# A change to a kernel

A Trainium2 kernel in raw Bass. Each change is traced through the code before it is run; then its result is given, and at the end why.

## The inputs

From the reference program:

~~~python
D_MODEL = 2048
BATCH = 1
SEQ = 256
DEPTH = 1
CHUNK = 64
HEAD_DIM = 64
HA = 16
KVA = 2
GA = HA // KVA
WINDOW = 128
WIN_PREV = WINDOW // CHUNK - 1
HB = 16
BAND_PREV = 8
REL_CLIP = 256
REL_TABLE = REL_CLIP + CHUNK
T5_BUCKETS = 32
T5_MAX_DISTANCE = 64
QA_W = HA * HEAD_DIM
KVA_W = KVA * HEAD_DIM
QB_W = HB * HEAD_DIM
SPLITS = [QA_W, QA_W + KVA_W, QA_W + 2 * KVA_W, QA_W + 2 * KVA_W + QB_W,
          QA_W + 2 * KVA_W + 2 * QB_W, QA_W + 2 * KVA_W + 3 * QB_W,
          QA_W + 2 * KVA_W + 3 * QB_W + D_MODEL]
IN_W = QA_W + 2 * KVA_W + 3 * QB_W + 2 * D_MODEL
N_EXPERTS = 16
N_GROUPS = 4
EPG = N_EXPERTS // N_GROUPS
TOP_K = 2
D_FF = D_MODEL // 2
PLE_DIM = 256
ALPHA = (2.0 * DEPTH) ** 0.25
BETA = (8.0 * DEPTH) ** -0.25
LN_EPS = 1e-5
NEG_INF = -1e30
kernel_name = "hybrid_chunk_causal_gated_moe_block"
~~~

The reference program's inputs, by name, type and shape:

~~~text
x: float32 [1, 256, 2048]
p: float32 [1, 1, 256, 256]
w_in: float32 [1, 2048, 8448]
w_pa: float32 [1, 1024, 2048]
w_pb: float32 [1, 1024, 2048]
w_o: float32 [1, 2048, 2048]
attn_sinks: float32 [1, 16]
relb_table: float32 [1, 320, 16]
ln1_g: float32 [1, 2048]
ln1_b: float32 [1, 2048]
w_router: float32 [2048, 16]
b_router: float32 [16]
w1: float32 [1, 16, 2048, 1024]
w3: float32 [1, 16, 2048, 1024]
w2: float32 [1, 16, 1024, 2048]
w_ple: float32 [1, 256, 2048]
w_ple_gate: float32 [1, 2048, 2048]
ln2_g: float32 [1, 2048]
ln2_b: float32 [1, 2048]
t5_table: float32 [32, 16]
~~~

## The kernel

This version passes the check below. Parts that the changes do not touch are left out, as marked.

~~~python
from contextlib import ExitStack
import concourse.bass as bass
from concourse import mybir
import numpy as np
F32 = mybir.dt.float32
F32R = mybir.dt.float32r
I32 = mybir.dt.int32
ALU = mybir.AluOpType
ACT = mybir.ActivationFunctionType
AX = mybir.AxisListType
P = 128
SEQ, D, FF, PLE = 256, 2048, 1024, 256
CHUNK, HD, HA, KVA, HB = 64, 64, 16, 2, 16
REL_CLIP, REL_TABLE = 256, 320
T5_BUCKETS, T5_MAX_DISTANCE = 32, 64
NE, NG, EPG = 16, 4, 4
# ... lines 17 to 20 left out
TT = SEQ // P
KT = D // P
PANEL = 512
NP_ = D // PANEL
# ... lines 25 to 30 left out
RING = 6
CW = 2048
N_KVA, N_Q, N_V, N_G, N_M, N_PLE, N_O = 2, 24, 8, 32, 16, 2, 16
N_PG = 4 * NP_
K_KVA = 0
K_Q = K_KVA + N_KVA
K_V = K_Q + N_Q
K_G = K_V + N_V
K_M = K_G + N_G
K_O = K_M + N_M
# ... lines 41 to 50 left out
UNIT = CW // 4
UBUF = 4
def first_at(u):
    return 2 * u + max(0, u - PG_AHEAD)
SLOTS = 64
# ... lines 56 to 58 left out
P_KVA, P_Q, P_V, P_G, P_M, P_O, P_PLE = 1, 2, 8, 10, 18, 26, 30
# ... lines 60 to 76 left out
def build(nc, x, p, w_in, w_pa, w_pb, w_o, attn_sinks, relb_table, ln1_g, ln1_b, w_router, b_router,
          w1, w3, w2, w_ple, w_ple_gate, ln2_g, ln2_b, t5_table, square, bucket, out):
    with ExitStack() as ctx:
        def sb(name, shape, dt=F32):
            return ctx.enter_context(nc.sbuf_tensor(name, shape, dt))
        def sem(name):
            return ctx.enter_context(nc.semaphore(name))
        ring = sb("ring", [P, RING, CW])
        X = sb("X", [P, TT, D])
        XH = sb("XH", [P, KT, SEQ], F32R)
        XL = sb("XL", [P, KT, SEQ], F32R)
        WH = sb("WH", [P, UBUF, UNIT], F32R)
        WL = sb("WL", [P, UBUF, UNIT], F32R)
        biasB = sb("biasB", [P, HB, SEQ])
        QKT = sb("QKT", [P, 24, SEQ])
        KA = sb("KA", [P, KVA, SEQ])
        VA = sb("VA", [P, TT, KVA * HD])
        VB = sb("VB", [P, TT, HB * HD])
        gates = sb("gates", [P, 2, KT, SEQ])
        S = sb("S", [P, 2, 2, SEQ])
        PT = sb("PT", [P, 2, 4, P])
        ident = sb("ident", [P, P])
        tri = sb("tri", [P, P])
        WR2 = sb("WR2", [P, KT, 2, NE], F32R)
# ... lines 101 to 103 left out
        posm = sb("posm", [P, TT, ECOLS])
        wsel = sb("wsel", [P, TT, ECOLS])
# ... lines 106 to 109 left out
        stats = sb("stats", [P, TT, NP_, 6])
        mv = sb("mv", [P, TT, 2])
        rstd = sb("rstd", [P, TT])
        shift = sb("shift", [P, TT])
        epst = sb("epst", [P, 1])
        n_more_t = sb("n_more_t", [1, 1], I32)
        biasA = X[:, :, :].rearrange("q t d -> q (t d)").rearrange("q (h k) -> q h k", h=HA)
        acc = biasB[:, :, :].rearrange("q h k -> q (h k)").rearrange("q (t d) -> q t d", t=TT)
        ple = QKT[:, 0:16, :].rearrange("q a b -> q (a b)").rearrange("q (t d) -> q t d", t=TT)
# ... lines 119 to 124 stand in the diff
        vecB = gates[0:HB, 0, 0:2, :].rearrange("h a b -> h (a b)")[:, 0:VEC]
        slots = VA[:, 0, 0:SLOTS]
        pnat = S[:, 0, :, :]
        g1 = VB[:, :, :].rearrange("q t d -> q (t d)")
        b1 = QKT[:, 16:24, :].rearrange("q a b -> q (a b)")
        g2, b2 = g1, b1
        rt = gates[:, 1, 8, :]
        sig = gates[:, 1, 9:13, :].rearrange("q a b -> q (a b)").rearrange("q (t n) -> q t n", t=TT)
        XG = gates[:, 0, 0:8, :].rearrange("q a b -> q (a b)").rearrange("q (k s) -> q k s", k=KT)
        Y = gates[:, 0, 8:16, :].rearrange("q a b -> q (a b)")
        HS = gates[:, 1, 0:4, :].rearrange("q a b -> q (a b)")
        HT = gates[:, 1, 4:8, :].rearrange("q a b -> q (a b)").rearrange("q (k s) -> q k s", k=FF // P)
        CT = gates[:, 1, 13, :]
        OH = gates[:, 1, 14, :].rearrange("q (t e s) -> q t e s", t=TT, e=2)
        OHW = gates[:, 1, 15, :].rearrange("q (t e s) -> q t e s", t=TT, e=2)
        ones = PT[:, 1, 0, :]
# ... lines 141 to 145 left out
        r_m, r_s, r_w = rt[:, 224:226], rt[:, 226:228], rt[:, 228:230]
        r_c, r_c3 = rt[:, 230:231], rt[:, 231:234]
        PS = ctx.enter_context(nc.psum_tensor("PS", [P, 8, 512], F32))
        B_LOGIT, B_PT, B_Y = 4, 6, 7
        B_H1, B_H3, B_Y4 = 0, 2, 4
        scratch = nc.dram_tensor("bias_vectors", [HA + HB, VEC], F32, kind="Internal").ap()
        weights_in = [sem(f"weights_in{s}") for s in range(RING)]
        weights_used = sem("weights_used")
        wh_ready, wl_ready = sem("wh_ready"), sem("wl_ready")
        units_used = sem("units_used")
        hi_ready, lo_ready = sem("hi_ready"), sem("lo_ready")
        x_in = sem("x_in")
        const_in = sem("const_in")
        table_in = sem("table_in")
        small_in = sem("small_in")
        vec_ready = sem("vec_ready")
        vec_out = sem("vec_out")
        bias_in = sem("bias_in")
        bias_masked = sem("bias_masked")
        sink_ready = sem("sink_ready")
# ... lines 166 to 171 stand in the diff
        pt_ps, pt_ready, y_ps, y_ready = sem("pt_ps"), sem("pt_ready"), sem("y_ps"), sem("y_ready")
        gate_sig, merged = sem("gate_sig"), sem("merged")
        p_in, p_ps = sem("p_in"), sem("p_ps")
        ln_in = sem("ln_in")
        ln2_in = sem("ln2_in")
        var_ready, std_ready, shift_ready = sem("var_ready"), sem("std_ready"), sem("shift_ready")
        scaled, gained = sem("scaled"), sem("gained")
        x1_pool, x1_dve = sem("x1_pool"), sem("x1_dve")
        wr_hi, wr_lo = sem("wr_hi"), sem("wr_lo")
        ple_added = sem("ple_added")
        router_ps, rmax_ready, rexp_ready, mask_ready, pos_ps, routed = (
            sem("router_ps"), sem("rmax_ready"), sem("rexp_ready"), sem("mask_ready"), sem("pos_ps"), sem("routed"))
        sig_ready, acc_written = sem("sig_ready"), sem("acc_written")
        onehot_ready, gathered, xg_act, xg_dve = sem("onehot_ready"), sem("gathered"), sem("xg_act"), sem("xg_dve")
        silu_ready, h_ready, y_act, y_dve = sem("silu_ready"), sem("h_ready"), sem("y_act"), sem("y_dve")
        ht_ps, ht_act, ht_dve = sem("ht_ps"), sem("ht_act"), sem("ht_dve")
        spread_ready, ct_ps, ct_ready = sem("spread_ready"), sem("ct_ps"), sem("ct_ready")
        sum_ps = sem("sum_ps")
        out_pool, out_dve, out_done = sem("out_pool"), sem("out_dve"), sem("out_done")
# ... lines 191 to 193 left out
        def piece(r, t, h):
            return r[:, t, h * (D // 2):(h + 1) * (D // 2)]
# ... lines 196 to 199 left out
        H_Y, H_M, H_P, H_X1 = 8, 12, 16, 17
# ... lines 201 to 205 left out
        def _(sp):
            def load(k, src, width):
                if k >= RING:
                    last, count = released[k - RING]
                    sp.wait_ge(last, count)
                sp.dma_start(slot_kn(k, width), src).then_inc(weights_in[k % RING], 16)
            released = [(wl_ready, 4 * (k + 1)) for k in range(K_MOE)]
            for u in range(UPS):
                released += [(weights_used, 2 * u + 1), (weights_used, 2 * u + 2)]
                if u >= PG_AHEAD:
                    released.append((wl_ready, 4 * (K_PG + u + 1)))
# ... lines 217 to 224 stand in the diff
            for c0 in (C_QA, C_QA + PANEL, C_QB, C_QB + PANEL, C_KB, C_KB + PANEL, C_VB, C_VB + PANEL,
                       *(C_GA + PANEL * j for j in range(2 * NP_))):
                for q in range(4):
                    load(k, rows(w_in[0], 4 * q, 4, c0, PANEL), PANEL)
                    k += 1
            for j in range(NP_):
                for w in (w_pa, w_pb):
# ... lines 232 to 234 left out
            for j in range(NP_):
# ... lines 236 to 243 left out
            def expert_chunk(pair, c):
# ... lines 245 to 248 left out
                return w2[0][expert, P * q:P * (q + 1), :].rearrange("e (k p) n -> p (e k) n", p=P), D
# ... lines 250 to 259 left out
            def pair_loads(pair, i):
                for c in range(PAIR):
                    src, width = expert_chunk(pair, c)
                    sp.wait_ge(weights_used, i * PAIR + (PAIR + c - RING + 1))
                    sp.dma_start(slot_kn(K_LOOP + c, width), src).then_inc(weights_in[(K_LOOP + c) % RING], 16)
            with sp.Fori(0, NPAIR - 1) as i:
                pair_loads(i + 1, i)
            sp.wait_ge(routed, 1)
            n_more = sp.value_load(n_more_t[0:1, 0:1], min_val=NPAIR - 1, max_val=NPAIR * MAXPASS - 1)
            with sp.If(n_more > NPAIR - 1):
                with sp.Fori(NPAIR - 1, n_more, NPAIR) as i:
                    with sp.Fori(0, NPAIR) as pair:
                        pair_loads(pair, i + pair)
        @block.gpsimd
        def _(pool):
# ... lines 275 to 279 left out
            for g in range(4):
                band = bass.AP(tensor=scratch.tensor, offset=8 * g * VEC, ap=[[1, P], [VEC, 8], [1, SEQ]])
                pool.dma_start((biasA, biasB)[g // 2][:, 8 * (g % 2):8 * (g % 2) + 8, :], band).then_inc(bias_in, 16)
            for s in range(32):
                kt = s % 2 + 1
                pool.wait_ge(rden_ready, s + 1)
                for sub in range(2):
                    last = pool.tensor_scalar(S[:, s % 2, sub, 0:kt * P], S[:, s % 2, sub, 0:kt * P],
                                              rden[:, s % 2, sub:sub + 1], None, ALU.mult)
                last.then_inc(probs_ready, 1)
            def layer_norm_bias(r, n, pieces, b, done):
                for i in range(0, len(pieces), 2):
                    t, h = pieces[i]
                    pool.wait_ge(gained, 4 * n + i + 1)
                    pool.tensor_tensor(piece(r, t, h), piece(r, t, h), b[:, h * (D // 2):(h + 1) * (D // 2)], ALU.add).then_inc(done, 1)
            layer_norm_bias(X, 0, PIECES1, b1, x1_pool)
            for n in range(4 * K_PG + 4, 4 * K_MOE):
                pool.wait_ge(wh_ready, n + 1)
                pool.tensor_tensor(WL[:, n % UBUF, :], slot(n // 4)[:, UNIT * (n % 4):UNIT * (n % 4) + UNIT],
                                   WH[:, n % UBUF, :].bitcast(F32), ALU.subtract).then_inc(wl_ready, 1)
            layer_norm_bias(acc, 1, PIECES2, b2, out_pool)
        @block.scalar
        def _(act):
            act.dma_start(ident[:, :], square[:, 0:P]).then_inc(const_in, 16)
# ... lines 304 to 311 left out
            def split_hi(d, q, k=None, body=None):
# ... lines 313 to 318 left out
                if n >= UBUF:
                    act.wait_ge(units_used, n - UBUF + 1 if body is None else body * (4 * more) + (n - UBUF + 1))
                act.copy(WH[:, n % UBUF, :], slot(k)[:, UNIT * q:UNIT * q + UNIT]).then_inc(wh_ready, 1)
            def split_chunk(d, body=None):
                for q in range(4):
                    split_hi(d, q, body=body)
            def transposed_hi(first, groups, banks):
                for g in groups:
                    act.wait_ge(xt_ps, first + g + 1)
                    act.copy(XH[:, 2 * g:2 * g + 2, :].rearrange("q a b -> q (a b)"), PS[:, g % banks, :]).then_inc(hi_ready, 1)
            transposed_hi(0, range(8), 8)
            for c in range(N_KVA + 1):
                split_chunk(K_KVA + c)
            act.wait_ge(units_used, 4 * K_Q)
            for kv in range(KVA):
                for half in range(2):
                    last = act.copy(KA[HD * half:HD * half + HD, kv, :], PS[HD * kv:HD * kv + HD, 2 * P_KVA, 0:SEQ])
                last.then_inc(ev_act, 1)
            with act.Fori(0, N_Q // (4 * LOOP_PANELS)) as body:
                for j in range(LOOP_PANELS):
                    for c in range(1, 5):
                        split_chunk(K_Q + 4 * j + c, body)
                    act.wait_ge(units_used, body * (16 * LOOP_PANELS) + 4 * (K_Q + 4 * j + 4))
                    bank = body * 2 if j % 2 == 0 else body * -2 + 2
                    act.copy(QKT[:, bass.ds(body * (4 * LOOP_PANELS) + 4 * j, 2), :].rearrange("q a b -> q (a b)"),
                             PS[:, bass.ds(bank, 1), :].rearrange("q a b -> q (a b)")).then_inc(ev_act, 1)
            for j in range(2):
                for c in range(1, 5):
                    split_chunk(K_V + 4 * j + c)
                act.wait_ge(units_used, 4 * (K_V + 4 * j + 4))
                act.copy(VB[:, 0, PANEL * j:PANEL * (j + 1)], PS[:, 2 * ((P_V + j) % 2), :]).then_inc(ev_act, 1)
            def exps(s):
                act.wait_ge(max_ready, s + 1)
                kt = s % 2 + 1
                for sub in range(2):
                    last = act.activation(S[:, s % 2, sub, 0:kt * P], S[:, s % 2, sub, 0:kt * P], ACT.Exp,
                                          bias=nmax[:, s % 2, sub:sub + 1], accum_out=esum[:, s % 2, sub:sub + 1])
                if s < 16:
                    last = act.activation(esink[:, s % 2, :], esink[:, s % 2, :], ACT.Exp)
                last.then_inc(exp_ready, 1)
            def pt_copy(s):
                act.wait_ge(pt_ps, s + 1)
                kt = s % 2 + 1
                act.copy(PT[:, s % 2, 0:2 * kt, :].rearrange("q a b -> q (a b)"),
                         PS[:, B_PT, 0:2 * kt * P]).then_inc(pt_ready, 1)
            def gate_copy(j):
# ... lines 365 to 370 stand in the diff
                exps(s)
                split_hi(K_G + s + 1, 0)
                if s % 4 == 0 and s >= 4:
                    gate_copy(s // 4 - 1)
                for q in range(1, 4):
                    split_hi(K_G + s + 1, q)
# ... lines 377 to 390 stand in the diff
            act.dma_start(pnat, p[0, 0].rearrange("(t q) c -> q t c", q=P)).then_inc(p_in, 16)
            act.dma_start(WR, w_router.rearrange("(k p) e -> p k e", p=P)).then_inc(p_in, 16)
            act.dma_start(slots, square[:, 3 * P:]).then_inc(p_in, 16)
            act.wait_ge(ev_dve, P_M)
            act.wait_ge(ev_act, P_M)
            for n in range(2 * NP_):
# ... lines 397 to 405 stand in the diff
                split_chunk(K_O + c)
            act.wait_ge(p_ps, 1)
            act.copy(XH[:, KT - 2:, :].rearrange("q a b -> q (a b)"), PS[:, B_PT, :]).then_inc(hi_ready, 1)
            act.wait_ge(p_in, 48)
            act.copy(WR2[:, :, 0, :], WR).then_inc(wr_hi, 1)
            def layer_norm_scale(r, n, pieces, between=None):
                act.wait_ge(var_ready, n + 1)
                act.activation(rstd[:, :], mv[:, :, 1], ACT.Sqrt, bias=epst[:, 0:1]).then_inc(std_ready, 1)
                act.wait_ge(shift_ready, n + 1)
                for i, (t, h) in enumerate(pieces):
# ... lines 416 to 423 left out
            def ple_copy(n):
                act.wait_ge(units_used, 4 * (K_PLE + n // 2 + 1))
                act.copy(ple[:, :, PANEL * n:PANEL * n + PANEL], PS[:, 2 * n:2 * n + 2, :]).then_inc(ev_act, 1)
            layer_norm_scale(X, 0, PIECES1, ple_split)
# ... lines 428 to 433 left out
            split_chunk(K_PG)
# ... lines 435 to 439 left out
            for t in range(TT):
                last = act.activation(r_ex[:, NE * t:NE * t + NE], r_rank[:, NE * t:NE * t + NE], ACT.Exp,
                                      bias=r_m[:, t:t + 1], accum_out=r_s[:, t:t + 1])
            last.then_inc(rexp_ready, 1)
            for j in range(NP_):
                act.mul(acc[:, :, PANEL * j:PANEL * j + PANEL], X[:, :, PANEL * j:PANEL * j + PANEL], ALPHA).then_inc(acc_written, 1)
            def ple_gate(n):
                act.wait_ge(units_used, 4 * (K_PG + 4 * n + 4))
# ... lines 448 to 451 left out
            for c in range(1, PG_AHEAD):
                split_chunk(K_PG + c)
            act.wait_ge(routed, 1)
            n_more = act.value_load(n_more_t[0:1, 0:1], min_val=NPAIR - 1, max_val=NPAIR * MAXPASS - 1)
            def gathered_copy(it, ahead):
                act.wait_ge(gathered, it(1, ahead + 1))
                act.copy(XG[:, 0:8, :].rearrange("q k s -> q (k s)"),
                         PS[:, 0:2, :].rearrange("q a b -> q (a b)")).then_inc(xg_act, 1)
            def ct_copy(it):
                act.wait_ge(ct_ps, it(1, 0))
                act.copy(CT, PS[:, B_Y4, 0:SEQ]).then_inc(ct_ready, 1)
            gathered_copy(FIRST, 0)
            def pair_steps(it):
# ... lines 465 to 484 left out
                act.copy(HT[:, 0:4, :].rearrange("q k s -> q (k s)"), PS[:, B_H1, :]).then_inc(ht_act, 1)
                gathered_copy(it, 1)
                act.wait_ge(weights_used, it(PAIR, PAIR))
                act.copy(Y[:, 0:2 * PANEL], PS[:, B_Y4:B_Y4 + 2, :].rearrange("q a b -> q (a b)")).then_inc(y_act, 1)
# ... lines 489 to 493 left out
            for i, (t, h) in enumerate(PIECES2):
                act.wait_ge((out_pool, out_dve)[i % 2], i // 2 + 1)
                act.dma_start(out[0, t * P:(t + 1) * P, h * (D // 2):(h + 1) * (D // 2)], piece(acc, t, h)).then_inc(out_done, 16)
            act.wait_ge(out_done, 16 * len(PIECES2))
        @block.tensor
        def _(pe):
# ... lines 500 to 503 left out
            def unit(n, more=0):
                pe.wait_ge(wl_ready, more + (n + 1))
            def parts(lhs, rhs):
                return (lhs[0], rhs[0]), (lhs[0], rhs[1]), (lhs[1], rhs[0])
            def columns(d, ps, blocks, first, last, more=0):
                o = ps.rearrange("q a (b t) -> q (a b) t", t=SEQ)
                for q in range(4):
                    n = 4 * d + q
                    unit(n, more)
                    for m in range(4):
                        w = [W[:, n % UBUF, P * m:P * m + P] for W in (WH, WL)]
                        x_ = [A[:, blocks + q, :] for A in (XH, XL)]
                        for i, (a, b) in enumerate(parts(w, x_)):
                            mm = pe.matmul(o[:, m, :], a, b, start=(first and q == 0 and m % 2 == 0 and i == 0),
                                           stop=(last and q == 3 and i == 2), skip_group_check=True)
                    mm.then_inc(units_used, 1)
            def tokens(d, ps, blocks, first, last, more=0):
                for q in range(4):
                    n = 4 * d + q
                    unit(n, more)
                    for t in range(TT):
                        w = [W[:, n % UBUF, :] for W in (WH, WL)]
                        x_ = [A[:, blocks + q, P * t:P * t + P] for A in (XH, XL)]
                        for i, (a, b) in enumerate(parts(x_, w)):
                            mm = pe.matmul(ps[:, t, :], a, b, start=(first and q == 0 and i == 0),
                                           stop=(last and q == 3 and i == 2), skip_group_check=True)
                    mm.then_inc(units_used, 1)
            def transpose_x(groups, banks):
                for g in groups:
                    for b in range(4):
# ... lines 534 to 543 stand in the diff
                n = min(P, REL_TABLE - P * a)
# ... lines 545 to 562 stand in the diff
                    pe.wait_ge(ev_dve, body * 2 + (P_Q + j - 1))
                    for c in range(4):
                        columns(K_Q + 4 * j + c, bank_pair(P_Q + j), 4 * c, c == 0, c == 3, body * 32)
            for j in range(2):
                pe.wait_ge(ev_act, P_V + j - 1)
                pe.wait_ge(ev_dve, P_V + j - 1)
                for c in range(4):
                    tokens(K_V + 4 * j + c, bank_pair(P_V + j), 4 * c, c == 0, c == 3)
            def logits(s):
                br, i, t = s // 16, s % 16 // 2, s % 2
                keys = P * (t + 1)
                pe.wait_ge(max_ready, s)
                for sub in range(2):
                    h = slice(HD * sub, HD * sub + HD)
                    rhs = KA[h, i // 4, 0:keys] if br == 0 else QKT[h, 16 + i, 0:keys]
                    mm = pe.matmul(PS[:, B_LOGIT + sub, 0:keys], QKT[h, 8 * br + i, P * t:P * t + P],
                                   rhs, start=True, stop=True)
                mm.then_inc(logits_ps, 1)
            def transposes(s):
                t = s % 2
                pe.wait_ge(probs_ready, s + 1)
                pe.wait_ge(pt_ready, s)
                for sub in range(2):
                    for k in range(t + 1):
                        n = sub * (t + 1) + k
                        mm = pe.transpose(PS[:, B_PT, P * n:P * n + P], S[:, s % 2, sub, P * k:P * k + P], ident[:, :])
                mm.then_inc(pt_ps, 1)
            def values(s):
# ... lines 591 to 602 stand in the diff
            for s in range(34):
# ... lines 604 to 609 stand in the diff
                    transposes(s - 1)
                if 2 <= s:
                    values(s - 2)
                if s < 32:
                    j, c = s // 4, s % 4
                    if c == 0:
                        pe.wait_ge(ev_act, P_G + j - 1)
                        pe.wait_ge(ev_dve, P_G + j - 1)
                    columns(K_G + s, bank_pair(P_G + j), 4 * c, c == 0, c == 3)
            pe.wait_ge(ev_act, P_M)
            with pe.Fori(0, N_M // 8) as body:
                for n in range(4):
                    pe.wait_ge(ev_dve, body * 4 + (P_M + n - 1))
                    for c in range(2):
                        pe.wait_ge(lo_ready, H_Y + 2 * (n % 2) + c + 1)
                        columns(K_M + 2 * n + c, bank_pair(P_M + n), 8 * (n % 2) + 4 * c, c == 0, c == 1, body * 32)
            with pe.Fori(0, N_O // 8) as body:
                for j in range(2):
                    pe.wait_ge(ev_dve, body * 2 + (P_O + j - 1))
                    for c in range(4):
                        pe.wait_ge(lo_ready, H_M + c + 1)
                        tokens(K_O + 4 * j + c, bank_pair(P_O + j), 4 * c, c == 0, c == 3, body * 32)
            pe.wait_ge(p_in, 48)
            for k in range(2):
                for t in range(TT):
                    mm = pe.transpose(PS[:, B_PT, P * (2 * k + t):P * (2 * k + t) + P], pnat[:, t, P * k:P * k + P], ident[:, :])
            mm.then_inc(p_ps, 1)
            pe.wait_ge(lo_ready, H_X1)
            pe.wait_ge(ev_dve, P_PLE)
            for c in range(N_PLE):
                for q in range(4):
                    n = 4 * (K_PLE + c) + q
                    k, b = q // 2, 4 * c + 2 * (q % 2)
                    unit(n)
                    for t in range(TT):
                        w = [W[:, n % UBUF, :] for W in (WH, WL)]
                        x_ = [A[:, KT - 2 + k, P * t:P * t + P] for A in (XH, XL)]
                        for i, (a, m) in enumerate(parts(x_, w)):
                            mm = pe.matmul(PS[:, b + t, :], a, m, start=(k == 0 and i == 0), stop=(k == 1 and i == 2),
                                           skip_group_check=True)
                    mm.then_inc(units_used, 1)
            pe.wait_ge(ev_act, P_M + 2)
            for half in range(2):
                pe.wait_ge(x1_pool, half + 1)
                pe.wait_ge(x1_dve, half + 1)
                transpose_x(range(4 * half, 4 * half + 4), 4)
                pe.wait_ge(lo_ready, H_X1 + 4 * half + 4)
                if half == 0:
                    pe.wait_ge(wr_lo, 1)
                    pe.wait_ge(ev_act, P_M + NP_)
                for k in range(KT // 2 * half, KT // 2 * (half + 1)):
                    for t in range(TT):
                        o = PS[:, B_LOGIT, 2 * NE * t:2 * NE * t + 2 * NE]
                        pe.matmul(o, XH[:, k, P * t:P * t + P], WR2[:, k, :, :].rearrange("q a e -> q (a e)"),
                                  start=(k == 0 and t == 0), stop=False, skip_group_check=True)
                        mm = pe.matmul(o[:, 0:NE], XL[:, k, P * t:P * t + P], WR2[:, k, 0, :],
                                       start=False, stop=(k == KT - 1), skip_group_check=True)
            mm.then_inc(router_ps, 1)
            def positions():
                pe.wait_ge(mask_ready, 1)
                m = r_mask.rearrange("q (t e) -> q t e", t=TT)
# ... lines 671 to 686 left out
            def gather(it, ahead):
                pe.wait_ge(onehot_ready, it(1, ahead + 1))
                o = PS[:, 0:4, :].rearrange("q a (k s) -> q (a k) s", s=2 * SLOTS)
                for k in range(KT):
                    for t in range(TT):
                        mm = pe.matmul(o[:, k, :], X[:, t, P * k:P * k + P], OH[:, t, :, :].rearrange("q e s -> q (e s)"),
                                       start=(k % 4 == 0 and t == 0), stop=(t == TT - 1), skip_group_check=True)
                mm.then_inc(gathered, 1)
# ... lines 695 to 702 left out
            def up(it, m, c):
                for e in range(2):
                    pair_arrived(it, first_at(W1C * m + c) + e, 2 * (W1C * m + c) + e)
                for q in range(2):
                    for f in range(2):
                        for e in range(2):
                            k = pair_slot(it, first_at(W1C * m + c) + e, 2 * (W1C * m + c) + e)
                            mm = pe.matmul(PS[SLOTS * e:SLOTS * e + SLOTS, (B_H1, B_H3)[m] + f, :],
# ... lines 711 to 713 left out
                mm.then_inc(weights_used, 2)
            def down(it, c):
                for e in range(2):
                    pair_arrived(it, first_at(UPS) + 2 * c + e, 2 * UPS + 2 * c + e)
                for j in range(NP_):
                    for e in range(2):
                        k = pair_slot(it, first_at(UPS) + 2 * c + e, 2 * UPS + 2 * c + e)
                        mm = pe.matmul(PS[SLOTS * e:SLOTS * e + SLOTS, B_Y4 + j, :], HT[:, c, SLOTS * e:SLOTS * e + SLOTS],
                                       slot(k)[:, PANEL * j:PANEL * j + PANEL],
                                       start=(c == 0), stop=(c == W1C - 1), skip_group_check=True)
                mm.then_inc(weights_used, 2)
            def turn_hidden(it):
                for f in range(2):
                    pe.wait_ge(h_ready, it(2, f + 1))
                    for b in range(4):
                        mm = pe.transpose(PS[:, B_H1 + f, P * b:P * b + P], HS[:, PANEL * f + P * b:PANEL * f + P * b + P], ident[:, :])
                    mm.then_inc(ht_ps, 1)
            def spread_matrix(it):
# ... lines 732 to 734 left out
                for t in range(TT):
                    mm = pe.transpose(PS[:, B_Y4, P * t:P * t + P], OHW[:, t, :, :].rearrange("q e s -> q (e s)"), ident[:, :])
                mm.then_inc(ct_ps, 1)
            def spread(it, n):
                if n == 0:
                    pe.wait_ge(ct_ready, it(1, 0))
                if n >= 4:
                    pe.wait_ge(acc_written, it(8, NP_ - 8 + n - 3))
# ... lines 743 to 745 left out
            def pair_steps(it):
                first = it is FIRST
                if not first:
# ... lines 749 to 751 left out
                for u in range(UPS):
                    up(it, u // W1C, u % W1C)
                    if first and u >= PG_AHEAD:
                        ple_gate(u)
                    if not first and u < 8:
# ... lines 757 to 760 left out
                if first:
                    pe.wait_ge(sig_ready, NP_)
                else:
                    pe.wait_ge(acc_written, it(8, NP_))
# ... lines 765 to 771 left out
            last = later(n_more)
            spread_matrix(last)
            for n in range(8):
                spread(last, n)
        @block.vector
        def _(dve):
# ... lines 778 to 786 left out
            def split_lo(d, q, k=None, body=None):
# ... lines 788 to 790 left out
                dve.tensor_tensor(WL[:, n % UBUF, :], slot(k)[:, UNIT * q:UNIT * q + UNIT],
                                  WH[:, n % UBUF, :].bitcast(F32), ALU.subtract).then_inc(wl_ready, 1)
            def split_chunk(d, body=None):
                for q in range(4):
                    split_lo(d, q, body=body)
            def transposed_lo(first, groups, banks):
                for g in groups:
                    dve.wait_ge(hi_ready, first + g + 1)
                    c = slice(2 * g, 2 * g + 2)
# ... lines 800 to 815 stand in the diff
                        split_chunk(K_Q + 4 * j + c, body)
                    dve.wait_ge(units_used, body * (16 * LOOP_PANELS) + 4 * (K_Q + 4 * j + 4))
                    bank = body * 2 + 1 if j % 2 == 0 else body * -2 + 3
                    dve.tensor_copy(QKT[:, bass.ds(body * (4 * LOOP_PANELS) + 4 * j + 2, 2), :].rearrange("q a b -> q (a b)"),
                                    PS[:, bass.ds(bank, 1), :].rearrange("q a b -> q (a b)")).then_inc(ev_dve, 1)
            dve.wait_ge(bias_in, 64)
            dve.memset(biasA[0:CHUNK, :, 3 * CHUNK:SEQ], NEG)
            dve.memset(biasA[CHUNK:P, :, P:SEQ], NEG)
            dve.memset(biasA[0:CHUNK, :, 0:CHUNK], NEG)
            dve.memset(biasB[0:CHUNK, :, 0:CHUNK], NEG).then_inc(bias_masked, 1)
            for j in range(2):
                for c in range(1, 5):
# ... lines 828 to 833 stand in the diff
                br, i, t = s // 16, s % 16 // 2, s % 2
                keys, b = P * (t + 1), s % 2
                dve.wait_ge(logits_ps, s + 1)
                if s >= 2:
                    dve.wait_ge(pt_ps, s - 1)
                ps = PS[:, B_LOGIT:B_LOGIT + 2, 0:keys]
                bias, h0 = (biasA, biasB)[br], 2 * i
                link(dve.scalar_tensor_tensor(out=S[:, b, :, 0:keys], in0=ps, scalar=SCALE,
                                              in1=bias[:, h0:h0 + 2, 0:keys][:, :, ::-1], op0=ALU.mult, op1=ALU.add))
                if br == 1:
                    dve.tensor_reduce(nmax[:, b, :], S[:, b, :, 0:keys], AX.X, ALU.max, negate=True).then_inc(max_ready, 1)
                else:
                    link(dve.tensor_reduce(nmax[:, b, :], S[:, b, :, 0:keys], AX.X, ALU.max, negate=True))
                    link(dve.tensor_tensor(nmax[:, b, :], nmax[:, b, :], nsink[:, 2 * i:2 * i + 2], ALU.min))
                    dve.tensor_tensor(esink[:, b, :], sink[:, 2 * i:2 * i + 2], nmax[:, b, :], ALU.add).then_inc(max_ready, 1)
            def denominators(s):
                b = s % 2
                dve.wait_ge(exp_ready, s + 1)
                if s < 16:
                    link(dve.tensor_tensor(esum[:, b, :], esum[:, b, :], esink[:, b, :], ALU.add))
                dve.reciprocal(rden[:, b, :], esum[:, b, :]).then_inc(rden_ready, 1)
# ... lines 855 to 868 stand in the diff
                    outputs(s - 2)
                denominators(s)
                split_lo(K_G + s + 1, 0)
                if s % 4 == 0 and s >= 4:
# ... lines 873 to 890 stand in the diff
                dve.wait_ge(gate_sig, n + 1)
                dve.wait_ge(units_used, 4 * (K_M + 2 * n + 2))
                b = 2 * ((P_M + n) % 2)
                dve.tensor_tensor(g, PS[:, b:b + 2, :].rearrange("q a b -> q (a b)"), g, ALU.mult).then_inc(ev_dve, 1)
                if br == 1:
# ... lines 896 to 904 stand in the diff
                dve.wait_ge(units_used, 4 * (K_O + 4 * j + 4))
                xs = X[:, :, PANEL * j:PANEL * j + PANEL]
                dve.scalar_tensor_tensor(out=xs, in0=xs, scalar=ALPHA,
                                         in1=PS[:, 2 * ((P_O + j) % 2):2 * ((P_O + j) % 2) + 2, :],
                                         op0=ALU.mult, op1=ALU.add).then_inc(ev_dve, 1)
                dve.wait_ge(ev_dve, P_O + j + 1)
                for t in range(TT):
                    last = dve.bn_stats(stats[:, t, j, :], X[:, t, PANEL * j:PANEL * j + PANEL])
            link(last)
            def layer_norm_gain(r, n, pieces, g, vectors, b, done, between=None):
                for t in range(TT):
                    last = dve.bn_aggr(mv[:, t, :], stats[:, t, :, :].rearrange("q a b -> q (a b)"))
                last.then_inc(var_ready, 1)
# ... lines 918 to 922 left out
                for i, (t, h) in enumerate(pieces):
                    dve.wait_ge(scaled, 4 * n + i + 1)
                    dve.tensor_tensor(piece(r, t, h), piece(r, t, h), g[:, h * (D // 2):(h + 1) * (D // 2)], ALU.mult).then_inc(gained, 1)
                    if i % 2 == 1:
                        dve.wait_ge(gained, 4 * n + i + 1)
                        dve.tensor_tensor(piece(r, t, h), piece(r, t, h), b[:, h * (D // 2):(h + 1) * (D // 2)], ALU.add).then_inc(done, 1)
                        if between is not None:
                            between(i)
            dve.wait_ge(hi_ready, H_X1)
            dve.tensor_tensor(XL[:, KT - 2:, :].rearrange("q a b -> q (a b)"), PS[:, B_PT, :],
                              XH[:, KT - 2:, :].rearrange("q a b -> q (a b)").bitcast(F32), ALU.subtract).then_inc(lo_ready, 1)
# ... lines 934 to 936 left out
            layer_norm_gain(X, 0, PIECES1, g1, ln_in, b1, x1_dve, ple_split)
            dve.wait_ge(wr_hi, 1)
            dve.tensor_tensor(WR2[:, :, 1, :], WR, WR2[:, :, 0, :].bitcast(F32), ALU.subtract).then_inc(wr_lo, 1)
            dve.memset(ones, 1.0)
            transposed_lo(H_X1, range(8), 4)
            split_chunk(K_PG)
            def te(a):
                return a.rearrange("q (t e) -> q t e", t=TT)
            def tge(a):
                return a.rearrange("q (t e) -> q t e", e=EPG)
            def rank(val, r, g, n):
                for i in range(n):
                    last = dve.memset(r[:, :, i], float(n - 1 - i))
                link(last)
                for s in range(1, n):
                    link(dve.tensor_tensor(g[:, :, 0:n - s], val[:, :, 0:n - s], val[:, :, s:n], ALU.is_ge))
                    link(dve.tensor_tensor(r[:, :, s:n], r[:, :, s:n], g[:, :, 0:n - s], ALU.add))
                    link(dve.tensor_tensor(r[:, :, 0:n - s], r[:, :, 0:n - s], g[:, :, 0:n - s], ALU.subtract))
            def route():
                dve.wait_ge(router_ps, 1)
                link(dve.tensor_reduce(te(r_rank), PS[:, B_LOGIT, 0:2 * TT * NE].rearrange("q (t a e) -> q t e a", t=TT, e=NE),
                                       AX.X, ALU.add))
                dve.tensor_reduce(r_m, te(r_rank), AX.X, ALU.max, negate=True).then_inc(rmax_ready, 1)
                dve.wait_ge(rexp_ready, 1)
                link(dve.reciprocal(r_s, r_s))
                link(dve.tensor_tensor(te(r_pr), te(r_ex), r_s.unsqueeze(2).broadcast_to([P, TT, NE]), ALU.mult))
                link(dve.tensor_tensor(te(r_sel), te(r_pr), brt[:, :].unsqueeze(1).broadcast_to([P, TT, NE]), ALU.add))
# ... lines 964 to 972 left out
                last = dve.tensor_reduce(r_w, te(r_g), AX.X, ALU.add)
                last.then_inc(dve_step, 1)
                dve.wait_ge(dve_step, steps[0])
                link(dve.reciprocal(r_w, r_w))
                dve.tensor_tensor(te(r_g), te(r_g), r_w.unsqueeze(2).broadcast_to([P, TT, NE]), ALU.mult).then_inc(mask_ready, 1)
# ... lines 978 to 998 left out
            dve.wait_ge(acc_written, NP_)
            dve.wait_ge(routed, 1)
            n_more = dve.value_load(n_more_t[0:1, 0:1], min_val=NPAIR - 1, max_val=NPAIR * MAXPASS - 1)
            def onehots(it2):
                for e in range(2):
                    for t in range(TT):
                        last = dve.tensor_scalar(OH[:, t, e, :], slots, posm[:, t, bass.ds(it2 + e, 1)], None, ALU.is_equal)
                last.then_inc(onehot_ready, 1)
            def spread_weights(it2):
                for e in range(2):
                    for t in range(TT):
                        last = dve.tensor_scalar(OHW[:, t, e, :], slots, posm[:, t, bass.ds(it2 + e, 1)],
                                                 wsel[:, t, bass.ds(it2 + e, 1)], ALU.is_equal, ALU.mult)
                last.then_inc(spread_ready, 1)
# ... lines 1013 to 1023 left out
            def pair_steps(it):
                if it is FIRST:
# ... lines 1026 to 1031 left out
                    dve.wait_ge(ple_added, NP_)
# ... lines 1033 to 1051 left out
            for n in range(8):
                add_sum(end, n)
                dve.wait_ge(acc_written, end(8, NP_ - 7 + n))
                last = dve.bn_stats(stats[:, n // 4, n % 4, :], acc[:, n // 4, PANEL * (n % 4):PANEL * (n % 4) + PANEL])
# ... lines 1056 to 1073 left out
~~~

## The check

Each version is built for the chip and then run in the instruction-level simulator with its race detector on. The run must end, and the outputs must be finite and agree with the reference within bounds. A version can fail by a data race, a semaphore race, a deadlock, NaN or inf, wrong values, a read of memory that it has not written, or a refusal by the build. The simulator fills memory that was never written with NaN and refuses most reads of bytes that still belong to an earlier tile.

## Change 1, to the kernel above

~~~diff
--- before.py
+++ after.py
@@ -119,6 +119,7 @@
         WR = S[:, 1, 0, :].rearrange("q (k e) -> q k e", e=NE)
         buckets = S[0:T5_BUCKETS, 0, :, :].rearrange("q a b -> q (a b)")[:, 0:VEC]
         t5t = S[0:T5_BUCKETS, 1, 0, 0:HA]
+        VAT = S[:, 1, 1, :]
         relt = PT[:, 0, 0, 0:3 * HB].rearrange("q (a h) -> q a h", a=3)
         flip = PT[:, 0, 1, :]
         vecA = PT[0:HA, 1, 0:3, :].rearrange("h a b -> h (a b)")
@@ -166,6 +167,7 @@
         vec_ps = sem("vec_ps")
         xt_ps = sem("xt_ps")
         ev_act, ev_dve = sem("ev_act"), sem("ev_dve")
+        va_ps, va_ready = sem("va_ps"), sem("va_ready")
         logits_ps = sem("logits_ps")
         dve_step = sem("dve_step")
         max_ready, exp_ready, rden_ready, probs_ready = sem("max_ready"), sem("exp_ready"), sem("rden_ready"), sem("probs_ready")
@@ -217,8 +219,10 @@
             released += [(weights_used, 2 * UPS + c + 1) for c in range(2 * W1C)]
             def rows(w, k0, nk, c0, width):
                 return w[k0 * P:(k0 + nk) * P, c0:c0 + width].rearrange("(k p) n -> p k n", p=P)
-            for t in range(TT):
-                sp.dma_start(X[:, t, :], x[0, t * P:(t + 1) * P, :]).then_inc(x_in, 16)
+            for h in range(2):
+                c = slice(h * (D // 2), (h + 1) * (D // 2))
+                for t in range(TT):
+                    sp.dma_start(X[:, t, c], x[0, t * P:(t + 1) * P, c]).then_inc(x_in, 16)
             for c in range(N_KVA):
                 load(K_KVA + c, rows(w_in[0], 8 * c, 8, C_KA, 2 * KVA * HD), 2 * KVA * HD)
             k = K_Q
@@ -365,6 +369,9 @@
                 act.wait_ge(units_used, 4 * (K_G + 4 * j + 4))
                 act.copy(gates[:, j // 4, 4 * (j % 4):4 * (j % 4) + 2, :].rearrange("q a b -> q (a b)"),
                          PS[:, 2 * ((P_G + j) % 2), :]).then_inc(ev_act, 1)
+            def operand_hi(blocks, g):
+                act.copy(XH[:, 4 * g:4 * g + 4, :].rearrange("q a b -> q (a b)"),
+                         blocks[:, 4 * g:4 * g + 4, :].rearrange("q a b -> q (a b)")).then_inc(hi_ready, 1)
             for s in range(32):
                 if s >= 1:
                     pt_copy(s - 1)
@@ -377,14 +384,15 @@
                 if s == 16:
                     for t in range(TT):
                         act.dma_start(X[:, t, :], x[0, t * P:(t + 1) * P, :]).then_inc(x_in, 16)
+                if s >= 30:
+                    act.wait_ge(y_ready, 16)
+                    act.wait_ge(units_used, 4 * (K_M - 33 + s))
+                    operand_hi(QKT, s - 30)
             pt_copy(31)
             gate_copy(7)
+            act.wait_ge(units_used, 4 * K_M)
             act.wait_ge(y_ready, 32)
-            def operand_hi(blocks, g):
-                act.copy(XH[:, 4 * g:4 * g + 4, :].rearrange("q a b -> q (a b)"),
-                         blocks[:, 4 * g:4 * g + 4, :].rearrange("q a b -> q (a b)")).then_inc(hi_ready, 1)
-            act.wait_ge(units_used, 4 * K_M)
-            for g in range(4):
+            for g in range(2, 4):
                 operand_hi(QKT, g)
             act.dma_start(g1, ln1_g.partition_broadcast(P).rearrange("p a d -> p (a d)")).then_inc(ln_in, 16)
             act.dma_start(b1, ln1_b.partition_broadcast(P).rearrange("p a d -> p (a d)")).then_inc(ln_in, 16)
@@ -397,9 +405,14 @@
                 g = gates[:, n % 2, 4 * (n // 2):4 * (n // 2) + 4, :].rearrange("q a b -> q (a b)")
                 act.activation(g, g, ACT.Sigmoid).then_inc(gate_sig, 1)
                 split_chunk(K_M + 2 * n + 1)
+                if n == 2 * NP_ - 1:
+                    act.wait_ge(units_used, 4 * (K_O - 2))
+                    for g in range(2):
+                        act.wait_ge(merged, g + 1)
+                        operand_hi(gates[:, 0, :, :], g)
                 split_chunk(K_M + 2 * n + 2)
             act.wait_ge(units_used, 4 * K_O)
-            for g in range(4):
+            for g in range(2, 4):
                 act.wait_ge(merged, g + 1)
                 operand_hi(gates[:, 0, :, :], g)
             for c in range(1, N_O + 1):
@@ -534,10 +547,20 @@
                         k, t = 2 * g + b // 2, b % 2
                         mm = pe.transpose(PS[:, g % banks, P * b:P * b + P], X[:, t, P * k:P * k + P], ident[:, :])
                     mm.then_inc(xt_ps, 1)
-            pe.wait_ge(x_in, 16 * TT)
             pe.wait_ge(const_in, 48)
-            transpose_x(range(8), 8)
+            for half in range(2):
+                pe.wait_ge(x_in, 16 * TT * (half + 1))
+                transpose_x(range(4 * half, 4 * half + 4), 8)
             pe.wait_ge(lo_ready, H_Y)
+            for n in range(4 * K_KVA, 4 * K_Q):
+                unit(n)
+                for h in range(2):
+                    k = 2 * n + h
+                    for v in range(2):
+                        c = UNIT // 2 * h + P * v
+                        for i, (a, b) in enumerate(parts([W[:, n % UBUF, c:c + P] for W in (WH, WL)], [A[:, k, :] for A in (XH, XL)])):
+                            mm = pe.matmul(PS[:, 2 * P_KVA + v, 0:SEQ], a, b, start=(k == 0 and i == 0), stop=(k == KT - 1 and i == 2))
+                mm.then_inc(units_used, 1)
             pe.wait_ge(table_in, 64)
             pe.matmul(PS[0:HA, B_LOGIT, 0:VEC], t5t, buckets, start=True, stop=True)
             for a in range(3):
@@ -545,18 +568,6 @@
                 mm = pe.matmul(PS[0:HB, B_LOGIT + 1, P * (3 - a) - n:P * (3 - a)], relt[0:n, a, :], flip[0:n, P - n:P],
                                start=True, stop=True)
             mm.then_inc(vec_ps, 1)
-            for n in range(4 * K_KVA, 4 * K_Q):
-                unit(n)
-                for h in range(2):
-                    k = 2 * n + h
-                    keys, vals = ([W[:, n % UBUF, UNIT // 2 * h + P * v:UNIT // 2 * h + P * v + P] for W in (WH, WL)] for v in range(2))
-                    for i, (a, b) in enumerate(parts(keys, [A[:, k, :] for A in (XH, XL)])):
-                        pe.matmul(PS[:, 2 * P_KVA, 0:SEQ], a, b, start=(k == 0 and i == 0), stop=(k == KT - 1 and i == 2))
-                    for t in range(TT):
-                        for i, (a, b) in enumerate(parts([A[:, k, P * t:P * t + P] for A in (XH, XL)], vals)):
-                            mm = pe.matmul(PS[:, 2 * P_KVA + 1, P * t:P * t + P], a, b, start=(k == 0 and t == 0 and i == 0),
-                                           stop=(k == KT - 1 and i == 2), skip_group_check=True)
-                mm.then_inc(units_used, 1)
             with pe.Fori(0, N_Q // 8) as body:
                 for j in range(2):
                     pe.wait_ge(ev_act, body * 2 + (P_Q + j - 1))
@@ -591,12 +602,15 @@
                 br, i, t = s // 16, s % 16 // 2, s % 2
                 pe.wait_ge(pt_ready, s + 1)
                 pe.wait_ge(y_ready, s)
-                for sub in range(2):
-                    for k in range(t + 1):
+                for k in range(t + 1):
+                    for sub in range(2):
                         v = VA[:, k, HD * (i // 4):HD * (i // 4) + HD] if br == 0 else VB[:, k, HD * (2 * i + sub):HD * (2 * i + sub + 1)]
-                        mm = pe.matmul(PS[0:HD, B_Y, P * sub:P * sub + P], v, PT[:, s % 2, sub * (t + 1) + k, :],
-                                       start=(k == 0), stop=(k == t))
+                        mm = pe.matmul(PS[HD * sub:HD * sub + HD, B_Y, 0:P], v, PT[:, s % 2, sub * (t + 1) + k, :],
+                                       start=(k == 0), stop=(k == t), skip_group_check=True)
                 mm.then_inc(y_ps, 1)
+            for t in range(TT):
+                mm = pe.transpose(PS[:, B_PT, P * t:P * t + P], VAT[:, P * t:P * t + P], ident[:, :])
+            mm.then_inc(va_ps, 1)
             pe.wait_ge(bias_masked, 1)
             pe.wait_ge(ev_act, P_G - 1)
             pe.wait_ge(ev_dve, P_G - 1)
@@ -604,6 +618,7 @@
                 if s == 1:
                     pe.wait_ge(ev_act, P_G)
                     pe.wait_ge(ev_dve, P_G)
+                    pe.wait_ge(va_ready, 1)
                 if s < 32:
                     logits(s)
                 if 1 <= s <= 32:
@@ -800,16 +815,15 @@
                     dve.tensor_tensor(XL[:, c, :].rearrange("q a b -> q (a b)"), PS[:, g % banks, :],
                                       XH[:, c, :].rearrange("q a b -> q (a b)").bitcast(F32), ALU.subtract).then_inc(lo_ready, 1)
             transposed_lo(0, range(8), 8)
+            for c in range(N_KVA + 1):
+                split_chunk(K_KVA + c)
             dve.wait_ge(vec_ps, 1)
             dve.tensor_copy(vecA, PS[0:HA, B_LOGIT, 0:VEC]).then_inc(vec_ready, 1)
             dve.tensor_copy(vecB[:, VEC - REL_TABLE:VEC], PS[0:HB, B_LOGIT + 1, VEC - REL_TABLE:VEC]).then_inc(vec_ready, 1)
             dve.wait_ge(small_in, 32)
             dve.tensor_scalar(nsink[:, :], sink[:, :], -1.0, None, ALU.mult).then_inc(sink_ready, 1)
-            for c in range(N_KVA + 1):
-                split_chunk(K_KVA + c)
             dve.wait_ge(units_used, 4 * K_Q)
-            for t in range(TT):
-                dve.tensor_copy(VA[:, t, :], PS[:, 2 * P_KVA + 1, P * t:P * t + P]).then_inc(ev_dve, 1)
+            dve.tensor_copy(VAT, PS[:, 2 * P_KVA + 1, 0:SEQ]).then_inc(ev_dve, 2)
             with dve.Fori(0, N_Q // (4 * LOOP_PANELS)) as body:
                 for j in range(LOOP_PANELS):
                     for c in range(1, 5):
@@ -828,6 +842,8 @@
                     split_chunk(K_V + 4 * j + c)
                 dve.wait_ge(units_used, 4 * (K_V + 4 * j + 4))
                 dve.tensor_copy(VB[:, 1, PANEL * j:PANEL * (j + 1)], bank2(P_V + j, 1)).then_inc(ev_dve, 1)
+            dve.wait_ge(va_ps, 1)
+            dve.tensor_copy(VA[:, :, :].rearrange("q t d -> q (t d)"), PS[:, B_PT, 0:TT * P]).then_inc(va_ready, 1)
             dve.wait_ge(bias_masked, 1)
             dve.wait_ge(sink_ready, 1)
             def biased(s):
@@ -855,14 +871,16 @@
             def outputs(s):
                 br, i, t = s // 16, s % 16 // 2, s % 2
                 dve.wait_ge(y_ps, s + 1)
-                for sub in range(2):
-                    last = dve.tensor_copy(QKT[HD * sub:HD * sub + HD, 8 * br + i, P * t:P * t + P],
-                                           PS[0:HD, B_Y, P * sub:P * sub + P])
-                last.then_inc(y_ready, 1)
+                dve.tensor_copy(QKT[:, 8 * br + i, P * t:P * t + P], PS[:, B_Y, 0:P]).then_inc(y_ready, 1)
             def gate_copy(j):
                 dve.wait_ge(units_used, 4 * (K_G + 4 * j + 4))
                 dve.tensor_copy(gates[:, j // 4, 4 * (j % 4) + 2:4 * (j % 4) + 4, :].rearrange("q a b -> q (a b)"),
                                 bank2(P_G + j, 1)).then_inc(ev_dve, 1)
+            def operand_lo(blocks, first, g):
+                dve.wait_ge(hi_ready, first + g + 1)
+                c = slice(4 * g, 4 * g + 4)
+                dve.tensor_tensor(XL[:, c, :].rearrange("q a b -> q (a b)"), blocks[:, c, :].rearrange("q a b -> q (a b)"),
+                                  XH[:, c, :].rearrange("q a b -> q (a b)").bitcast(F32), ALU.subtract).then_inc(lo_ready, 1)
             for s in range(32):
                 biased(s)
                 if s >= 2:
@@ -873,18 +891,18 @@
                     gate_copy(s // 4 - 1)
                 for q in range(1, 4):
                     split_lo(K_G + s + 1, q)
+                if s >= 30:
+                    operand_lo(QKT, H_Y, s - 30)
             gate_copy(7)
             outputs(30)
             outputs(31)
-            def operand_lo(blocks, first, g):
-                dve.wait_ge(hi_ready, first + g + 1)
-                c = slice(4 * g, 4 * g + 4)
-                dve.tensor_tensor(XL[:, c, :].rearrange("q a b -> q (a b)"), blocks[:, c, :].rearrange("q a b -> q (a b)"),
-                                  XH[:, c, :].rearrange("q a b -> q (a b)").bitcast(F32), ALU.subtract).then_inc(lo_ready, 1)
-            for g in range(4):
+            for g in range(2, 4):
                 operand_lo(QKT, H_Y, g)
             for n in range(2 * NP_):
                 split_chunk(K_M + 2 * n + 1)
+                if n == 2 * NP_ - 1:
+                    for g in range(2):
+                        operand_lo(gates[:, 0, :, :], H_M, g)
                 split_chunk(K_M + 2 * n + 2)
                 j, br = n // 2, n % 2
                 g = gates[:, br, 4 * j:4 * j + 4, :].rearrange("q a b -> q (a b)")
@@ -896,9 +914,9 @@
                     dve.wait_ge(ev_dve, P_M + n + 1)
                     ga = gates[:, 0, 4 * j:4 * j + 4, :].rearrange("q a b -> q (a b)")
                     dve.tensor_tensor(ga, ga, g, ALU.add).then_inc(merged, 1)
-            for g in range(4):
+            for g in range(2, 4):
                 operand_lo(gates[:, 0, :, :], H_M, g)
-            dve.wait_ge(x_in, 32 * TT)
+            dve.wait_ge(x_in, 48 * TT)
             for j in range(NP_):
                 for c in range(1, 5):
                     split_chunk(K_O + 4 * j + c)
~~~

### Trace

1. Hunks in order.
 - `VAT = S[:, 1, 1, :]` names S bytes. New semaphores `va_ps`, `va_ready`.
 - SP: two X loads become four half-width loads, each `x_in` +16.
 - ACT: `operand_hi(QKT, 0..1)` moves into s=30, 31; `operand_hi(gates, 0..1)` moves into n=7.
 - PE: x transposes split by half on `x_in`; K/V projection moves ahead of the bias-vector matmuls and makes V transposed in bank 3; `values` puts sub 1 on partitions 64-127 of bank 7; VAT is transposed into bank 6; wait on `va_ready` at s=1.
 - DVE: splits move before `vec_ps`; VAT copy with `ev_dve` +2; VA copy; one-instruction `outputs`; `operand_lo` moved likewise; `x_in` wait becomes 48*TT.

2. The X loads. SP issues, with no wait between them, (h0,t0), (h0,t1), (h1,t0), (h1,t1), each `.then_inc(x_in, 16)`, total 64. PE runs `pe.wait_ge(x_in, 16 * TT * (half + 1))`: 32 for half 0, 64 for half 1. Half 0 then transposes groups 0-3, k = 0..7, columns 0..1023 of both token tiles, exactly the first two transfers.

3. Does 32 imply that those two landed? All four can be in flight at once when PE waits. The Trainium skill's DMA page states that completion is not FIFO per issuing engine, and that two in-flight DMAs sharing a semaphore let later engine completions fill the count of an earlier wait. Each load here covers 128 partitions, so 16 engines each post +1. A count of 32 can hold, for example, 16 from (h0,t0), 10 from (h0,t1) and 6 from (h1,t0). PE would then read X[:, 1, 0:1024] with six engines' shares missing.

4. Does another wait close it? Ahead of the loop stands `pe.wait_ge(const_in, 48)`. The ACT load of `ident` counts on it; its other loads are in lines left out. It is a different semaphore and no printed x load increments it. Half 1's wait for 64 is the full total and sound, but comes after the transposes of half 0. The old code waited for 16*TT when SP issued only two loads, again their full total. Other printed waits such as `bias_in` 64 (four loads) and `p_in` 48 (three loads) are also full totals. So the wait for 32 is the one that differing increments can meet. It stays open.

5. Final x count: 4*16 from SP plus 2*16 from ACT at s=16 gives 96 = 48*TT, so `dve.wait_ge(x_in, 48 * TT)` is a full total. The ACT reload follows PE's wait for 64 through the chain of transposes and evacuations.

6. K/V projection. Per unit n, h=0..1 gives k=2n+h, 0..15; columns 256h+128v pick keys then values. Outputs are banks 2 and 3, [128, 256] each, with start at k=0 and stop at k=15, one group per bank. Banks were read by the x evacuation; `pe.wait_ge(lo_ready, H_Y)` with 8 closes it, since each lo follows its hi.

7. Does moving splits ahead of `vec_ps` deadlock? DVE splits chunks 0..2, units 0..11. Unit 11 needs `units_used` 8, which PE supplies in the projection now also ahead of the vector matmuls. PE then does the vectors and DVE proceeds. Both engines moved in the same sense, so no cycle forms.

8. VAT. DVE writes it and adds 2 to `ev_dve`. PE's Q loop waits 1 then 2, and V waits P_V-1 = 7, so the VAT transposes see the write. Bank 6 was last read in the x evacuation. DVE waits `va_ps`, copies [128, 256] into VA and raises `va_ready`; PE waits that at s=1, before `transposes(0)` reuses bank 6 and before `values(0)` at s=2. `t5t` and `buckets` occupy other S bytes. `biased(1)` overwrites VAT only after the DVE wait on `va_ps`.

9. `values`: M=64 outputs at partitions 0-63 and 64-127 are distinct quadrant pairs, so sub 1's start does not clear sub 0's written bits. For t=1 the order is k0s0, k0s1, k1s0, k1s1, each accumulating in its own quadrants. `outputs` copies all 128 partitions to the same QKT rows as before.

10. Early QKT operands. At s=30 ACT waits `units_used` 4*(K_M-3), so gate chunk 28, last reader of blocks 0-3, is done; s=31 waits for chunk 29, blocks 4-7. `y_ready` 16 covers QKT blocks 0-7. PE reaches chunks 28 and 29 with splits from s=27 and 28, so no cycle. DVE's lo waits `hi_ready` 9 and 10; XL's readers are covered through ACT's wait.

11. Early merge operands. At n=7 ACT waits 4*(K_O-2), i.e. merge chunks through 13, the last readers of blocks 0-7 (n=6). `merged` 1 and 2 come from DVE's n=1 and n=3. Hi counts reach 13 and 14, matching H_M=12. PE's chunks 14 and 15 wait only for lo 11 and 12, already given. No deadlock.

12. Weighing: the relocated operands, the VAT path and the PSUM regrouping all close. What remains is the intermediate `x_in` wait for 32, with four unordered loads incrementing the same semaphore. It is also a data hazard on X, but the ambiguous wait is its form and is met first, at the start of PE's work. The forecast is a semaphore race; the doubt is whether the detector treats one SP queue's loads as ordered.

Verdict before the run: it fails with a semaphore race (chance of passing: 12 in 100).

### Result

The version failed with a semaphore race.

~~~text
SemaphoreRace: PE (I-2557) waits for semaphore $112 x_in >= 32, which can be met by SP (I-52) (incremented it to 16), SP (I-53) (incremented it to 32) and also by SP (I-54) (incremented it to 48), SP (I-55) (incremented it to 64): on hardware the wait may pass after either.
~~~

## Trying a fix

Step 3 found this fault: PE's half-0 wait `x_in >= 32` is meant for SP's I-52 and I-53, but I-54 and I-55 increment `x_in` too. The column halves need separate semaphores, which keeps the early transposes; DVE's reload total then becomes 64.

~~~diff
--- before.py
+++ after.py
@@ -156,5 +156,5 @@
         units_used = sem("units_used")
         hi_ready, lo_ready = sem("hi_ready"), sem("lo_ready")
-        x_in = sem("x_in")
+        x_in, x_right = sem("x_in"), sem("x_right")
         const_in = sem("const_in")
         table_in = sem("table_in")
@@ -223,5 +223,5 @@
                 c = slice(h * (D // 2), (h + 1) * (D // 2))
                 for t in range(TT):
-                    sp.dma_start(X[:, t, c], x[0, t * P:(t + 1) * P, c]).then_inc(x_in, 16)
+                    sp.dma_start(X[:, t, c], x[0, t * P:(t + 1) * P, c]).then_inc((x_in, x_right)[h], 16)
             for c in range(N_KVA):
                 load(K_KVA + c, rows(w_in[0], 8 * c, 8, C_KA, 2 * KVA * HD), 2 * KVA * HD)
@@ -550,5 +550,5 @@
             pe.wait_ge(const_in, 48)
             for half in range(2):
-                pe.wait_ge(x_in, 16 * TT * (half + 1))
+                pe.wait_ge((x_in, x_right)[half], 16 * TT)
                 transpose_x(range(4 * half, 4 * half + 4), 8)
             pe.wait_ge(lo_ready, H_Y)
@@ -917,5 +917,5 @@
             for g in range(2, 4):
                 operand_lo(gates[:, 0, :, :], H_M, g)
-            dve.wait_ge(x_in, 48 * TT)
+            dve.wait_ge(x_in, 32 * TT)
             for j in range(NP_):
                 for c in range(1, 5):
~~~

Each PE wait now asks for 32 on a semaphore that only its own two SP loads have raised. The ACT reload of `X` brings `x_in` to 64 and is ordered after PE's wait. DVE's `32 * TT` matches that total. The risks are one more semaphore, a left-out wait on `x_in`, and a second fault in the moved operands or in the `VAT` path. The printed orderings of those close, so a pass is likely. Chance of passing: 85 in 100.

The patched version passed the check.

The pass confirms that the split semaphores remove the reported race and that no second fault shows in this check; the patched version was not run on a chip. The patch cures the fault: each PE wait is the full total of its own two loads. It adds no order among the loads and keeps every part of the change. `x_in` still counts the ACT reload as well, which is safe because that reload follows PE's wait.

## Why change 1 failed

The deciding rule is on the Trainium skill's DMA page: completion is not FIFO per issuing engine, and a later DMA's early engine increments can fill the count of an earlier wait. Before the change, SP issued only two X loads, so PE waited for their full total, and the later reload came after PE had used them.

The result on a chip could be wrong: `transpose_x` for half 0 could read columns of X that have not landed. The same page reports stale partitions measured on trn2 from such sharing; this kernel was not run on a chip.

The trace in hindsight. Step 3 decided it, with step 4 finding no printed wait that orders the loads. Its example adds up: 16 + 10 + 6 is 32, with six of the second load's sixteen increments missing. The result settles step 12's doubt: loads from the one SP queue do not count as ordered. Step 5's total of 96 was right for the failing version; in the patched version it is divided into 32 for the right half and 64 for the left half with the reload. Step 7 partly rested on left-out lines, since the waits inside `split_lo` are not printed; step 4 said that the other `const_in` loads are unprinted.

To carry over. When a change splits loads that share a semaphore and waits for part of their sum, look for loads outside the awaited count that are ordered neither after that wait nor after the loads it counts; such a load can satisfy the wait early.
